# A change to a kernel

A Trainium2 kernel in raw Bass. Each change is traced through the code before it is run; then its result is given, and at the end why.

## The inputs

From the reference program:

~~~python
D_MODEL = 1024
BATCH = 1
SEQ = 512
DEPTH = 1
MEM_LEN = 256
CONV_CH = D_MODEL
CONV_K = 31
DIFF_HEADS = D_MODEL // 128
DIFF_HEAD_DIM = 64
DIFF_V_DIM = 2 * DIFF_HEAD_DIM
DIFF_WIDTH = DIFF_HEADS * DIFF_V_DIM
X_HEADS = 4
X_HEAD_DIM = D_MODEL // X_HEADS
X_WIDTH = X_HEADS * X_HEAD_DIM
N_BRANCH = 3
Q_BLOCK = 128
IN_SIZES = (
    2 * CONV_CH,
    CONV_CH,
    DIFF_WIDTH,
    DIFF_WIDTH,
    DIFF_WIDTH,
    DIFF_WIDTH,
    X_WIDTH,
    X_WIDTH,
    N_BRANCH * D_MODEL,
)
IN_COLS = sum(IN_SIZES)
IN_SPLITS = tuple(int(c) for c in np.cumsum(IN_SIZES)[:-1])
MIX_A = D_MODEL // 2
MIX_B = D_MODEL - MIX_A
CHUNK = 128
A_GROUPS = 4
A_GROUP_DIM = MIX_A // A_GROUPS
B_HEAD_DIM = 64
B_HEADS = MIX_B // B_HEAD_DIM
LORA_W = 64
LORA_A = 64
LORA_G = 160
RWKV_COLS = 3 * MIX_B + LORA_W + LORA_A + LORA_G
IN_COLS_2 = 2 * MIX_A + RWKV_COLS
FFN_HIDDEN = ((8 * D_MODEL + 3 * 256 - 1) // (3 * 256)) * 256
ALPHA = (2 * DEPTH) ** 0.25
LN_EPS = 1e-5
def setup_inputs(seed=0):
    out = dict(first_inputs(seed))
    for name, value in second_inputs(seed + 1).items():
        if name != "x":
            out[name + "_2"] = value
    return out
def setup_inputs(seed=0):
    import zlib
    import numpy as np
    out = dict(_drawn_inputs(seed))
    spreads = {}
    factors = {'mem_norm_g': 8.0,
     'conv_dw_b': 7.106,
     'conv_ln_g': 5.176,
     'conv_ln_b': 31.511,
     'diff_qn_g': 4.538,
     'diff_kn_g': 4.833,
     'lambda_q1': 3.237,
     'lambda_q2': 200.0,
     'diff_subln_g': 4.407,
     'x_qn_g': 8.0,
     'x_kn_g': 8.0,
     'emb_ln_b_2': 2.793,
     'b_ada_2': 4.839,
     'sg_ln_g_2': 29.589,
     'sg_ln_b_2': 64.0,
     'b_s_2': 7.138,
     'w_up_2': 8.0,
     'a0_2': 8.0,
     'a_up_2': 3.065,
     'k_k_2': 182.474,
     'k_a_2': 8.0,
     'r_k_2': 3.428,
     'lnx_g_2': 28.423,
     'lnx_b_2': 64.0,
     'ln1_b_2': 2.82,
     'ln2_b_2': 2.905}
    for name, (base, spread) in spreads.items():
        noise = np.random.default_rng([zlib.crc32(name.encode()), seed]).standard_normal(out[name].shape)
        drawn = base * np.exp(spread * noise) if base else spread * noise
        out[name] = __import__('jax').numpy.asarray(drawn.astype(out[name].dtype))
    for name, factor in factors.items():
        out[name] = (out[name] * factor).astype(out[name].dtype)
    return out
~~~

## The kernel

This version passes the check below. Parts that the changes do not touch are left out, as marked.

~~~python
import itertools
import math
import numpy as np
import concourse.bass as bass
from concourse import mybir
FP32 = mybir.dt.float32
FP32R = mybir.dt.float32r
ACT = mybir.ActivationFunctionType
ALU = mybir.AluOpType
AX = mybir.AxisListType.X
P = 128
D = 1024
S = 512
M = 256
KT = D // P
# ... lines 16 to 65 left out
        for pair in range(KT // 2):
# ... lines 67 to 87 left out
    for half in range(2):
# ... lines 89 to 114 left out
    for half in range(2):
# ... lines 116 to 121 left out
    for half in range(2):
# ... lines 123 to 137 left out
    def up(self, *key):
        self.count += self.step
        if self.counting:
            assert key not in self.value, key
            self.value[key] = self.count
        assert self.value[key] == self.count, key
        return self.sem, self.step
    def at(self, *key):
        return self.sem, self.value.get(key, 1) if self.counting else self.value[key]
# ... lines 147 to 151 left out
    def up(self):
        self.count += 1
        return self.sem, 1
# ... lines 155 to 186 left out
        self.nc, self.at, self.end = nc, at, end
# ... lines 188 to 204 left out
def build(nc, dram, out):
# ... lines 206 to 217 left out
    def ring(aps):
        rings.append(Ring([Place(ap) for ap in aps]))
        return rings[-1]
# ... lines 221 to 285 left out
    x_rows = [second(f"x_rows{t}", [P, D]) for t in range(TT)]
    const_at = second.at
    lora_in = second("lora_in", [P, S])
    gd_T = second("gd_T", [P, 2, S])
    lora_w = second("lora_w", [P, MIX])
    g_up = second("g_up", [P, 2, MIX])
    keep = second("keep", [P, S])
    mask = second("mask", [P, 2 * CHUNK])
    levels = second("levels", [P, 6, CHUNK])
    ident_r = second("ident_r", [P, P], FP32R)
    ident_2 = second("ident_2", [P, CHUNK], FP32R)
    Bw_at = second.at
    Bw = [second(f"Bw{n}", [P, S]) for n in range(2)]
    loose_at = second.at
    here = Map(nc, loose_at, END)
    u_T = here("u_T", [P, FW, S])
    v_sg = here.pair("v_sg", [P, MIX])
    w_s = here("w_s", [P, 4 * P])
    w_sp = here.pair("w_sp", [P, 4 * P])
    rows = [here(f"rows{n}", [P, S]) for n in range(4)]
    here = Map(nc, Bw_at, loose_at)
    wide_mask = here("wide_mask", [P, 2, P])
    wide_levels = here("wide_levels", [P, 6, P])
    here = Map(nc, B_AT, M_AT)
    h2_T = here.pair("h2_T", [P, KT, S])
    here = Map(nc, Y_AT, H_AT)
    y_a = here.pair("y_a", [P, FW, S])
    here = Map(nc, H_AT, B_AT)
    AR = here("AR", [P, FW, 2, S])
    k_T = here("k_T", [P, FW, S])
    v_T = here("v_T", [P, FW, S])
    here, there = Map(nc, B_AT, M_AT), Map(nc, loose_at, END)
    work, tokens = [], []
    for n in range(2):
        LM0, LM1 = there(f"LM{n}a", [P, 2, TT, 3 * CHUNK]), here(f"LM{n}k", [P, 2, TT, 2 * CHUNK])
        V, Y, AL = here(f"V{n}", [P, 8, CHUNK]), here(f"Y{n}", [P, 8, CHUNK]), there(f"AL{n}", [P, 8, 2, CHUNK])
        work.append((LM0, LM1, AL[:, :, 1, :], Y, V, AL))
        tokens.append([(here if n else there)(f"tok{n}{c}", [P, TT, P]) for c in "kv"])
    state_at = there.at
    chunk_state = [(here(f"P_T{n}", [P, NC, CHUNK]), here(f"Z{n}", [P, NC, CHUNK])) for n in range(2)]
    there = Map(nc, state_at, END)
    f_sq, f_a, f_kk = ([scratch[n], None, scratch[n], None] for n in (2, 1, 6))
    f_sq[1], f_a[1], f_kk[1] = (there(f"f_{c}1", [P, S]) for c in ("sq", "a", "kk"))
    f_sq[3], f_a[3], f_kk[3] = scratch[7], here("f_a3", [P, S]), here("f_kk3", [P, S])
    here = Map(nc, H_AT, B_AT)
    y_b = here("y_b", [P, FW, 2, S], FP32R)
    here = Map(nc, H_AT, B_AT)
    h3_T = here.pair("h3_T", [P, KT, S])
    here = Map(nc, const_at, END)
    hidden = [here.pair(f"hidden{n}", [P, S]) for n in range(11)]
    ln_rows = [here(f"ln_rows{n}", [P, S]) for n in range(2)]
    here = Map(nc, B_AT, M_AT)
    hidden += [here.pair(f"hidden{n}", [P, S]) for n in range(11, 19)]
    here = Map(nc, Y_AT, H_AT)
    hidden += [here.pair(f"hidden{n}", [P, S]) for n in range(19, FT)]
    ln_rows += [here(f"ln_rows{n}", [P, S]) for n in range(2, 4)]
    here = Map(nc, H_AT, B_AT)
    last_squares = here("last_squares", [P, D])
    banks = [nc.alloc_psum_tensor(f"bank{n}", [P, 512], FP32) for n in range(8)]
    bank_places = [Place(bank[:, :]) for bank in banks]
    def bank_ring(numbers):
        rings.append(Ring([bank_places[n] for n in numbers]))
        return rings[-1]
# ... lines 349 to 356 stand in the diff
    def place_ring(numbers, extra=()):
        rings.append(Ring([places[n] for n in numbers] + [Place(t[:, :]) for t in extra]))
        return rings[-1]
    conv_gate_ring, sq_ring, conv_r_ring = place_ring((0, 1)), place_ring((2, 3, 4, 6, 7)), place_ring((5,))
    norm_ring, norm_ring_q = place_ring((8, 9, 0, 1)), place_ring((8, 9))
    x_gate_ring, p_ring, merge_ring = place_ring((0, 1, 2, 3)), place_ring((4, 5, 6, 7)), place_ring((8, 9, 10, 0, 1))
    norm_ring_d, d_gate_ring, o_ring = place_ring((0, 1)), place_ring((2, 3)), place_ring((4,))
    last_merge_ring = place_ring((0, 1), late_gates)
    act_ring, modulated_ring = place_ring((0, 1, 2, 3)), place_ring((2, 3, 4))
    sg_ring = place_ring((0, 1, 2, 3))
    s_ring = place_ring((), (*scratch[5:8], *more))
    s_out_ring, product_ring = place_ring((), (scratch[7], scratch[6])), place_ring((), scratch[5:8])
    final_ring = place_ring((), (scratch[7], *scratch[0:4]))
    f_logw, f_wall, f_total, s_sq = scratch[0], scratch[3], scratch[5], scratch[4:6]
    gate_tiles = {2: scratch[0:2], 5: scratch[5:7]}
    def column(name, n=0):
        at = COLUMN_AT[name] + n
        return columns[:, at:at + 1]
    def vector_columns(name, n=KT):
        return columns[:, COLUMN_AT[name]:COLUMN_AT[name] + n]
    small_of, small_at = {}, [0]
    def spot(*key, n=1):
        if key not in small_of:
            assert small_at[0] + n <= 376
            small_of[key] = small[:, small_at[0]:small_at[0] + n]
            small_at[0] += n
        return small_of[key]
    EPS6, EPS5, EPSG, SHIFT = eps[:, 0:1], eps[:, 1:2], eps[:, 2:3], eps[:, 3:4]
    class Mix:
        def __init__(self, part):
            self.part = part
        def __getitem__(self, key):
            lanes, k, tokens = key
            return y_a[self.part][lanes, k, tokens] if k < FW else y_b[lanes, k - FW, self.part, tokens]
    def key_turned_bank(h, c):
        return key_places["xk turned", h][:, cut(c, M)]
    def head_rows(m):
        return slice((m % 2) * HALF, (m % 2 + 1) * HALF)
    def cut(n, size=P):
        return slice(n * size, (n + 1) * size)
    def grid(ap, c=P):
        return ap.rearrange("p (n c) -> p n c", c=c)
    def by_part(ap, part):
        return ap.rearrange("p (n two) c -> p two n c", two=2)[:, part]
    def spread(ap, n):
        return ap.rearrange("p (o c) -> p o c", o=1).broadcast_to([P, n, ap.shape[1]])
    def corner(part):
        return cut(part, CHUNK), cut(part, CHUNK)
    consts = signal("consts_ready")
    pool_own = chain("pool_own")
    act_own = chain("act_own")
    dve_own = chain("dve_own")
    columns_loaded = signal("columns_loaded", 16)
    raw_loaded = [signal(f"raw{n}_loaded", 16) for n in range(RAW)]
    weight_hi, weight_lo, ada_done = signal("weight_hi"), signal("weight_lo"), signal("ada_done")
    weight_lo_pool = signal("weight_lo_pool")
    product = signal("product")
    taken = {"act": signal("taken_act"), "dve": signal("taken_dve")}
    x_loaded = [signal(f"x{t}_loaded", 16) for t in range(TT)]
    mem_loaded = [signal(f"mem{t}_loaded", 16) for t in range(MT)]
    again_loaded = [signal(f"x_again{t}_loaded", 16) for t in range(TT)]
    c_loaded, lam_loaded = signal("c_loaded", 16), signal("lam_loaded", 16)
# ... lines 419 to 424 left out
    turned, turned_hi, turned_lo = signal("turned"), signal("turned_hi"), signal("turned_lo")
    conv_tapped, conv_done = signal("conv_tapped"), signal("conv_done")
    conv_mean, conv_centred = signal("conv_mean"), signal("conv_centred")
    conv_parts, conv_parts_out = signal("conv_parts"), signal("conv_parts_out")
    conv_sq, conv_summed, conv_r = signal("conv_sq"), signal("conv_summed"), signal("conv_r")
# ... lines 430 to 459 left out
        progress.update(hi=0, lo=0)
# ... lines 461 to 482 left out
    def feed_hi(act, count=1):
        for _ in range(count):
            n = progress["hi"]
            if n == len(weights_of):
                return
            progress["hi"] += 1
            u = weights_of[n]
            act.wait_ge(*(weight_scaled.at(u) if plan[u][0][0] == "ffn_out" else raw_loaded[u % RAW].at(u)))
            if n >= SPLIT:
                act.wait_ge(*given_back(weights_of[n - SPLIT]))
            act.activation(parts[n % SPLIT][0][:, :], raw[u % RAW][:, :], ACT.Copy).then_inc(*weight_hi.up(u))
    def lo_ready(u):
        return weight_lo_pool.at(u) if u in by_pool else weight_lo.at(u)
# ... lines 496 to 520 left out
        for half in range(2):
# ... lines 522 to 588 left out
        for half in range(2):
# ... lines 590 to 643 left out
    def feature_unit(pe, label, bank, rhs, width=S, mid=None, ready=None):
# ... lines 645 to 713 left out
        for pair in range(KT // 2):
            pe_turn_pair(pe, what, tiles, g, pair)
    def pe_program(pe):
        pe.wait_ge(*consts.at())
        pe_turn_group(pe, "x", x_in, 0)
        pe_turn_group(pe, "x", x_in, 1)
        for n in range(KT - 1):
            feature_unit(pe, ("conv_b", n), unit_bank(pe, ("conv_b", n)), h_T,
                         ready=(lambda k: turned_lo.at("x", 1, k)) if n == 0 else None)
            feature_unit(pe, ("conv_a", n), unit_bank(pe, ("conv_a", n)), h_T)
            feature_unit(pe, ("conv_gate", n), unit_bank(pe, ("conv_gate", n)), h_T)
            if 2 <= n < 6:
                pe_turn_pair(pe, "mem", mem_in, 0, n - 2)
            feature_unit(pe, ("merge", 0, n), unit_bank(pe, ("merge", 0, n)), h_T,
                         mid=(lambda: pe_conv_mean(pe, n - 1)) if n else None)
        pe_last_tile(pe)
        pe_keys(pe)
        pe_cross(pe)
        pe_differential(pe)
        pe_first_out(pe)
        pe_second_in(pe)
        pe_rwkv(pe)
        pe_second_out(pe)
        pe_ffn(pe)
    def pe_conv_parts(pe, what, bank, tiles, ready, g):
        for j in range(4):
            pe.wait_ge(*ready.at(4 * g + j))
        for j in range(4):
            done = pe.matmul(bank[cut(j, 32), :], ones_all[:, 0:32], tiles(4 * g + j), start=g == 0, stop=g == 1)
        done.then_inc(*conv_parts.up(what, g))
    def pe_conv_total(pe, what, bank):
        pe.wait_ge(*conv_parts_out.at(what))
        return pe.matmul(bank, mean_of_32[:, :], conv_r_ring[what], start=True, stop=True)
    def pe_conv_mean(pe, n):
        if n % 4 == 3:
            bank = stats.take(pe, "mean", conv_normed, KT - 1) if n == 3 else stats["mean"]
            pe_conv_parts(pe, "mean", bank, lambda i: conv[:, i, :], conv_done, n // 4)
    def pe_conv_squares(pe, g):
        bank = square_places.take(pe, "conv_sq", conv_r) if g == 0 else square_places["conv_sq"]
        pe_conv_parts(pe, "squares", bank, lambda i: sq_ring["conv", i], conv_sq, g)
    def pe_key_pair(pe, half, pair, out_banks):
        token_unit(pe, ("xk", half), pair, out_banks, mem_T, lambda t: key_places.take(pe, ("xk", half, t), key_rows, half, t))
    def pe_key_turn(pe, half):
        for t in range(MT):
            pe.wait_ge(*key_rows.at(half, t))
        for h in (2 * half, 2 * half + 1):
            key_places.take(pe, ("xk turned", h), norm_lo, "xk", h, 1)
            for c in range(2):
                for t in range(MT):
                    done = pe.transpose(key_turned_bank(h, c)[:, cut(t)], norm_ring["xk", half, t][:, cut(2 * (h % 2) + c)], ident[:, :])
            done.then_inc(*key_turned.up(h))
    def pe_last_tile(pe):
        n = KT - 1
        def at_merge():
            pe_conv_mean(pe, n - 1)
        feature_unit(pe, ("conv_b", n), unit_bank(pe, ("conv_b", n)), h_T)
        feature_unit(pe, ("conv_a", n), unit_bank(pe, ("conv_a", n)), h_T)
        pe.wait_ge(*turned_lo.at("mem", 0, KT - 1))
        out_banks = []
        for pair in range(KT // 2):
            pe_key_pair(pe, 0, pair, out_banks)
        feature_unit(pe, ("conv_gate", n), unit_bank(pe, ("conv_gate", n)), h_T)
        feature_unit(pe, ("merge", 0, n), unit_bank(pe, ("merge", 0, n)), h_T, mid=at_merge)
    def pe_keys(pe):
        out_banks = []
        for pair in range(KT // 2):
# ... lines 780 to 797 stand in the diff
        if t == 0:
            pe.wait_ge(*norm_lo.at("xq", h, 1))
        for c in range(2):
            done = mm3(pe, bank[:, 0:M], (q_x[h % 2][0][:, c, cut(t)], q_x[h % 2][1][:, c, cut(t)]),
                       (k_x[0][:, 2 * h + c, :], k_x[1][:, 2 * h + c, :]), c == 0, c == 1)
        done.then_inc(*score.up("x", h, t))
    def pe_cross_turn(pe, h, t):
        bank = side.take(pe, ("xt", h, t), p_lo, "x", h, t)
        pe.wait_ge(*mixed.at("x", h, t))
        for j in range(MT):
            done = pe.transpose(bank[:, cut(j)], p_ring["x", h, t][:, cut(j)], ident[:, :])
        done.then_inc(*p_turned.up("x", h, t))
    def pe_cross_value(pe, h, c):
        bank = side.take(pe, ("xo", h, c), o_gated, "x", h, c)
        if c == 0:
            pe.wait_ge(*p_lo.at("x", h, TT - 1))
        cols = cut(2 * h + c)
        for j in range(MT):
            done = mm3(pe, bank, (v_x[0][:, j, cols], v_x[1][:, j, cols]), (p_T[0][:, j, :], p_T[1][:, j, :]), j == 0,
                       j == MT - 1)
        done.then_inc(*value.up("x", h, c))
    def pe_cross(pe):
        def first_scores():
            pe_cross_scores(pe, h - 1, 0)
            pe_cross_scores(pe, h - 1, 1)
        def first_turns():
            pe_cross_turn(pe, h - 1, 0)
            pe_cross_turn(pe, h - 1, 1)
        def query_sum():
            bank = stats.take(pe, ("xq", h), norm_r, "xq", h)
            for c in range(2):
                pe.wait_ge(*norm_sq.at("xq", h, c))
                done = pe.matmul(bank, ones_all[:, :], norm_ring_q["xq", h, c], start=c == 0, stop=c == 1)
            done.then_inc(*norm_sum.up("xq", h))
        def second_value():
            pe_cross_value(pe, h - 1, 1)
        for h in range(X_HEADS):
            if h == 1:
                for d in range(KT):
                    feature_unit(pe, ("proj", 0, d), unit_bank(pe, ("proj", 0, d)), branch,
                                 ready=(lambda k: branch_lo.at("conv", k)) if d == 0 else None)
                pe.wait_ge(*norm_lo.at("xk", X_HEADS - 1, 1))
                pe.wait_ge(*v_lo.at("x", 1, MT - 1))
            later = h > 0
            if h == 0:
                feature_unit(pe, ("x_gate", 0), unit_bank(pe, ("x_gate", 0)), h_T)
            feature_unit(pe, ("xq", 2 * h), unit_bank(pe, ("xq", 2 * h)), h_T, mid=first_scores if later else None)
            if later:
                pe_cross_scores(pe, h - 1, 2)
                pe_cross_scores(pe, h - 1, 3)
            feature_unit(pe, ("xq", 2 * h + 1), unit_bank(pe, ("xq", 2 * h + 1)), h_T, mid=first_turns if later else None)
            if later:
                pe_cross_turn(pe, h - 1, 2)
                pe_cross_turn(pe, h - 1, 3)
            if later:
                feature_unit(pe, ("x_gate", 2 * h), unit_bank(pe, ("x_gate", 2 * h)), h_T, mid=query_sum)
                pe_cross_value(pe, h - 1, 0)
            feature_unit(pe, ("x_gate", 2 * h + 1), unit_bank(pe, ("x_gate", 2 * h + 1)), h_T,
                         mid=second_value if later else query_sum)
        h = X_HEADS
        middle = {0: first_scores, 1: first_turns, 2: lambda: pe_cross_value(pe, h - 1, 0)}
        for step in range(KT + LEAD[1]):
            if step >= LEAD[1]:
# ... lines 861 to 884 left out
        bank = side.take(pe, ("dt", h, t), p_lo, "d", h, t)
# ... lines 886 to 890 left out
        bank = side.take(pe, ("do", h), o_normed, h)
# ... lines 892 to 898 left out
    def pe_diff_sum(pe, h):
        bank = stats.take(pe, ("do", h), o_r, h)
        pe.wait_ge(*o_sq.at(h))
        pe.matmul(bank, ones_all[:, :], o_ring[h], start=True, stop=True).then_inc(*o_sum.up(h))
    def pe_qk_sum(pe, what, h):
        bank = stats.take(pe, (what, h), norm_r, what, h)
# ... lines 905 to 969 left out
        for half in range(2):
# ... lines 971 to 983 left out
        for pair in range(KT // 2):
# ... lines 985 to 1001 left out
    def pe_features(pe, f):
# ... lines 1003 to 1006 left out
        bank = feature_banks(f).take(pe, ("w", f), act_f, f, "log_w")
        pe.matmul(bank, lora_w[0:HALF, cols], lora_in[0:HALF, :], start=True, stop=True).then_inc(*pe_f.up(f, "w"))
        bank = feature_banks(f).take(pe, ("a", f), act_f, f, "a")
        pe.matmul(bank, lora_w[HALF:P, cols], lora_in[HALF:P, :], start=True, stop=True).then_inc(*pe_f.up(f, "a"))
        yield
        bank = stats.take(pe, ("kk", f), dve_f, f, "clamped")
# ... lines 1013 to 1020 left out
    def pe_tokens(pe, f):
        bank = stats.take(pe, ("bonus", f), dve_f, f, "bonus")
# ... lines 1023 to 1035 left out
    def pe_square(pe, bank, lhs, rhs, m, rows, lanes, start=True):
        return pe.matmul(bank[lanes, cut(m, CHUNK)], lhs(m, rows), rhs(m, rows), start=start, stop=start or m == 7)
    def pe_squares(pe, bank, lhs, rhs, start=True, crossed=False, turned=False):
# ... lines 1039 to 1042 left out
    def pe_level(pe, banks, Y, V, table, crossed):
        for m in range(8):
            for part in range(2):
                rows = cut(part ^ crossed, CHUNK)
                x_done = pe_square(pe, banks[0], table(Y), table(V), m, rows, cut(part, CHUNK))
                y_done = pe_square(pe, banks[1], table(V), table(Y), m, rows, cut(1 - part, CHUNK))
# ... lines 1049 to 1112 left out
        pair = [wide.take(pe, ("GH", f, half), (act_c, dve_c)[half], f, "GH", half) for half in range(2)]
# ... lines 1114 to 1124 left out
        pair = [wide.take(pe, ("QP", f, part), dve_c, f, "Q", part) for part in range(2)]
# ... lines 1126 to 1135 left out
        pair = [wide.take(pe, ("ZY", f, part), act_c, f, "y0", part) for part in range(2)]
# ... lines 1137 to 1156 left out
    def pe_states(pe, f):
# ... lines 1158 to 1171 left out
        bank = state_banks(f).take(pe, ("later", f), dve_s, f, "later")
# ... lines 1173 to 1180 left out
        bank = state_banks(f).take(pe, ("mean", f), dve_s, f, "centred")
        pe.wait_ge(*dve_s.at(f, "later"))
        pe.matmul(bank, ones_head[:, :], y0, start=True, stop=True).then_inc(*pe_s.up(f, "mean"))
        yield
        bank = state_banks(f).take(pe, ("var", f), act_s, f, "r")
# ... lines 1186 to 1188 left out
        bank = state_banks(f).take(pe, ("gate", f), dve_s, f, "y")
# ... lines 1190 to 1213 left out
        for half in range(2):
# ... lines 1215 to 1220 left out
        for pair in range(KT // 2 - 1):
# ... lines 1222 to 1285 left out
    def act_norm_root(act, what, h, bank, o, size, width=S):
# ... lines 1287 to 1291 left out
    def act_program(act):
# ... lines 1293 to 1301 left out
        for n in range(KT - 1):
# ... lines 1303 to 1306 left out
            feed_hi(act)
            if n:
                act_conv_out(act, n - 1)
            act_take(act, ("merge", 0, n), y_T[:, n, :], ACT.Sigmoid)
            feed_hi(act)
            if n == 0:
                for t in range(MT):
                    act_square_rows(act, "mem", t, mem_in[t], mem_loaded[t])
                act.wait_ge(*c_loaded.at())
                activate(act, silu_row[:, :], silu_row[:, :], ACT.Silu).then_inc(*silu_row_ready.up())
            if 2 <= n < 6:
                for k in (2 * n - 4, 2 * n - 3):
                    act_turned(act, "mem", mem_T[0], "mem_norm_g", 0, k)
        act_keys(act)
        act_cross(act)
        act_differential(act)
        act_first_out(act)
        act_second_in(act)
        act_rwkv(act)
        act_second_out(act)
        act_ffn(act)
    def act_conv_out(act, n):
        act.wait_ge(*conv_tapped.at(n))
        act.activation(conv[:, n, :], conv_places["conv", n], ACT.Copy).then_inc(*conv_done.up(n))
    def act_keys(act):
        def squares(half):
            for t in range(MT):
                o = norm_ring.take(act, ("xk", half, t), key_turned, 2 * half + 1)
                act.wait_ge(*product.at("xk", half, "tile", t))
                for m in range(2):
                    activate(act, o[:, cut(m, X_DIM)], key_places["xk", half, t][:, cut(m, X_DIM)], ACT.Square,
                             accum=spot("xk", half, "sq", n=4)[:, 2 * t + m:2 * t + m + 1]).then_inc(*act_own.up())
        def root(half):
            act.wait_ge(*act_own.last())
            act_root(act, spot("xk", half, "r", n=4), spot("xk", half, "sq", n=4), spot("xk", half, "ln", n=4), 1.0 / X_DIM, EPS6,
                     key_rooted.up(half))
        def key_hi(half):
            for h in (2 * half, 2 * half + 1):
                act.wait_ge(*key_turned.at(h))
                for c in range(2):
                    activate(act, k_x[0][:, 2 * h + c, :], key_turned_bank(h, c), ACT.Copy, scale=column("x_kn_g", c)).then_inc(
                        *norm_hi.up("xk", h, c))
        def centred_squares(n):
            o = sq_ring.take(act, ("conv", n), conv_parts, "squares", n // 4)
            act.wait_ge(*conv_centred.at(n))
            act.activation(o, conv[:, n, :], ACT.Square).then_inc(*conv_sq.up(n))
        def parts_out(what, bank, *freed):
            o = conv_r_ring.take(act, what, *freed)
            act.wait_ge(*conv_parts.at(what, 1))
            act.activation(o, bank, ACT.Copy).then_inc(*conv_parts_out.up(what))
        def silu(n):
            o = silu_ring.take(act, n, branch_lo, "conv", n)
            act.wait_ge(*conv_normed.at(n))
            activate(act, o, conv[:, n, :], ACT.Silu, bias=column("conv_ln_b", n), scale=column("conv_ln_g", n)).then_inc(
                *conv_silu.up(n))
            if n:
                act_branch_hi(act, "conv", n - 1, silu_ring[n - 1], conv_gated.at(n - 1))
        def values(half):
            for t in range(MT):
                act.wait_ge(*product.at("xv", half, "tile", t))
                act.activation(v_x[0][:, t, cut(half, 512)], value_places["xv", half, t], ACT.Copy).then_inc(*v_hi.up("x", half, t))
        n = KT - 1
        feed_hi(act)
# ... lines 1370 to 1420 stand in the diff
        def exps(h, t):
            o = p_ring.take(act, ("x", h, t), p_turned, "x", h, t)
            act.wait_ge(*top.at("x", h, t))
            activate(act, o[:, 0:M], side["xs", h, t][:, 0:M], ACT.Exp, bias=spot("x", h % 2, t, "top"),
                     accum=spot("x", h % 2, t, "sum")).then_inc(*expd.up("x", h, t))
        def turns(h, t):
            if t == 0 and h > 0:
                act.wait_ge(*value.at("x", h - 1, 1))
            act.wait_ge(*p_turned.at("x", h, t))
            act.activation(p_T[0][:, :, cut(t)], grid(side["xt", h, t][:, 0:M]), ACT.Copy).then_inc(*p_hi.up("x", h, t))
        def squares(h):
            for c in range(2):
                o = norm_ring_q.take(act, ("xq", h, c), norm_lo, "xq", h, c)
                act.wait_ge(*product.at("xq", 2 * h + c))
                act.activation(o, units["xq", 2 * h + c], ACT.Square).then_inc(*norm_sq.up("xq", h, c))
        def query_hi(h):
            for c in range(2):
                if h > 1 and c == 0:
                    act.wait_ge(*score.at("x", h - 2, TT - 1))
                act.wait_ge(*taken["dve"].at("xq", 2 * h + c))
                act.activation(q_x[h % 2][0][:, c, :], norm_ring_q["xq", h, c], ACT.Copy).then_inc(*norm_hi.up("xq", h, c))
        def gate(h, c):
            n = 2 * h + c
            act_take(act, ("x_gate", n), x_gate_ring.take(act, n, branch_lo, "cross", n), ACT.Silu)
        def gated_hi(h, c):
            n = 2 * h + c
            if n == 0:
                act.wait_ge(*product.at("proj", 0, KT - 1))
            act_branch_hi(act, "cross", n, x_gate_ring[n], o_gated.at("x", h, c))
        for h in range(X_HEADS):
            later = h > 0
            if h == 1:
                feed_hi(act, KT)
            if later:
                exps(h - 1, 0)
                exps(h - 1, 1)
            feed_hi(act)
            if later:
                exps(h - 1, 2)
                exps(h - 1, 3)
                turns(h - 1, 0)
                turns(h - 1, 1)
            if h == 0:
                gate(h, 0)
                feed_hi(act)
                exp_table(act)
            feed_hi(act)
            squares(h)
            if later:
                turns(h - 1, 2)
                turns(h - 1, 3)
            act_norm_root(act, "xq", h, stats["xq", h], norm_ring_q["xq", h, 0], X_DIM)
            query_hi(h)
            if later:
                feed_hi(act)
                gate(h, 0)
            if later:
                gated_hi(h - 1, 0)
            feed_hi(act)
            gate(h, 1)
            if later:
                gated_hi(h - 1, 1)
# ... lines 1483 to 1502 left out
    def act_differential(act):
# ... lines 1504 to 1529 left out
        def o_root(h):
            act.wait_ge(*o_sum.at(h))
            act_root(act, o_ring[h], stats["do", h], o_ring[h], 1.0 / P, EPS6, o_r.up(h))
# ... lines 1533 to 1538 left out
        for h in range(HEADS):
# ... lines 1540 to 1547 left out
            act_norm_root(act, "dq", h, stats["dq", h], norm_ring_d["dq", h], HALF)
# ... lines 1549 to 1567 left out
            act_norm_root(act, "dk", h, stats["dk", h], norm_ring_d["dk", h], HALF)
# ... lines 1569 to 1791 left out
        for half in range(2):
# ... lines 1793 to 1804 left out
    def act_ffn(act):
# ... lines 1806 to 1816 left out
        for t in range(TT):
            mean, square = last_spots(t)
            act.wait_ge(*last_mean.at(t))
            activate(act, last_squares[:, :], x_rows[t][:, :], ACT.Square, bias=mean, accum=square).then_inc(*act_own.up())
# ... lines 1821 to 1826 left out
    def dve_rest(dve, o, full, hi, step):
        dve.wait_ge(*step)
        return dve.tensor_tensor(o, full, view(hi), ALU.subtract)
    def dve_turned(dve, what, pair, gain, g, k):
        dve.wait_ge(*turned_hi.at(what, g, k))
        fused(dve, pair[1][:, k, turned_columns(g)], turned_bank(what, g, k), column(gain, k),
              view(pair[0][:, k, turned_columns(g)]), ALU.mult, ALU.subtract).then_inc(*turned_lo.up(what, g, k))
    def dve_root_rows(dve, what, t, source):
        dve.wait_ge(*rooted.at(what, t))
        dve.tensor_scalar(source[:, :], source[:, :], spot(what, "r", t), None, ALU.mult).then_inc(*row_ready.up(what, t))
    def dve_branch_lo(dve, name, n, source):
        dve_rest(dve, branch[1][:, n, :], source, branch[0][:, n, :], branch_hi.at(name, n)).then_inc(*branch_lo.up(name, n))
    def dve_piece_stat(dve, what, t, source, pieces, n):
        found = spot(ROW_SPOT[what], t, "stats", n=6 * pieces)
        dve.bn_stats(found[:, 6 * n:6 * n + 6], source[:, cut(n, 512)]).then_inc(*dve_own.up())
    def dve_row_stat(dve, what, t, source, pieces, done=0):
        found = spot(ROW_SPOT[what], t, "stats", n=6 * pieces)
        for n in range(done, pieces):
            dve_piece_stat(dve, what, t, source, pieces, n)
        dve.wait_ge(*dve_own.last())
        dve.bn_aggr(spot(ROW_SPOT[what], t, "mv", n=2), found).then_inc(*row_stat.up(what, t))
    def dve_row_norm(dve, what, t, source, got):
        dve.wait_ge(*row_root.at(what, t))
        dve.tensor_scalar(source, source, spot(ROW_SPOT[what], t, "mv", n=2)[:, 0:1], spot(ROW_SPOT[what], t, "r"), ALU.subtract,
                          ALU.mult).then_inc(*got)
    def dve_program(dve):
        dve.wait_ge(*columns_loaded.at())
        for t in range(TT):
            dve_root_rows(dve, "x", t, x_in[t])
        for g in range(2):
            for k in range(KT):
                dve_turned(dve, "x", h_T, "norm_g", g, k)
                if k == KT - 1 or g and k == KT // 2:
                    feed_lo(dve)
        for n in range(KT):
            feed_lo(dve)
            dve.wait_ge(*taken["act"].at("conv_b", n))
            dve.wait_ge(*product.at("conv_a", n))
            mult(dve, u_pad[n % 2][:, PAD:PAD + S], units["conv_a", n], conv_gate_ring[n]).then_inc(*taken["dve"].up("conv_a", n))
            if n == 1:
                for t in range(MT):
                    dve_root_rows(dve, "mem", t, mem_in[t])
            dve_taps(dve, n)
        dve_keys(dve)
        dve_cross(dve)
        dve_differential(dve)
        dve_first_out(dve)
        dve_second_in(dve)
        dve_rwkv(dve)
        dve_second_out(dve)
        dve_ffn(dve)
    def dve_taps(dve, n):
        def weight(j):
            return column("conv_dw", j * KT + n)
        u = u_pad[n % 2]
        if n == 0:
            dve.wait_ge(*turned_lo.at("x", 1, KT - 1))
        o = conv_places.take(dve, ("conv", n), conv_done, n)
        dve.wait_ge(*taken["dve"].at("conv_a", n))
        dve.tensor_scalar(o, u[:, 0:S], weight(0), column("conv_dw_b", n), ALU.mult, ALU.add).then_inc(*dve_own.up())
        for j in range(1, CONV_K):
            dve.wait_ge(*dve_own.last())
            done = fused(dve, o, u[:, j:j + S], weight(j), o, ALU.mult, ALU.add)
# ... lines 1890 to 1897 stand in the diff
    def dve_key_rows(dve, half):
        dve.wait_ge(*key_rooted.at(half))
        for t in range(MT):
            for m in range(2):
                r = spot("xk", half, "r", n=4)[:, 2 * t + m:2 * t + m + 1]
                done = dve.tensor_scalar(norm_ring["xk", half, t][:, cut(m, X_DIM)], key_places["xk", half, t][:, cut(m, X_DIM)], r, None,
                                         ALU.mult)
            done.then_inc(*key_rows.up(half, t))
    def dve_key_lo(dve, half):
        for h in (2 * half, 2 * half + 1):
            dve.wait_ge(*norm_hi.at("xk", h, 1))
            for c in range(2):
                fused(dve, k_x[1][:, 2 * h + c, :], key_turned_bank(h, c), column("x_kn_g", c), view(k_x[0][:, 2 * h + c, :]), ALU.mult,
                      ALU.subtract).then_inc(*norm_lo.up("xk", h, c))
    def dve_keys(dve):
        def centre(n):
            if n == 0:
                dve.wait_ge(*conv_mean.at())
            fused(dve, conv[:, n, :], stats["mean"], -1.0 / D, conv[:, n, :], ALU.mult, ALU.add).then_inc(*conv_centred.up(n))
        def normed(n):
            mult(dve, conv[:, n, :], conv[:, n, :], stats["mean"]).then_inc(*conv_normed.up(n))
        def gated(n):
            dve.wait_ge(*conv_silu.at(n))
            mult(dve, silu_ring[n], silu_ring[n], conv_gates[:, n, :]).then_inc(*conv_gated.up(n))
            if n:
                dve_branch_lo(dve, "conv", n - 1, silu_ring[n - 1])
            if n + 2 < KT:
                normed(n + 2)
        def values(half):
            for t in range(MT):
# ... lines 1928 to 1947 stand in the diff
        def tops(h, t):
            dve.wait_ge(*score.at("x", h, t))
            dve.tensor_reduce(spot("x", h % 2, t, "top"), side["xs", h, t][:, 0:M], AX, ALU.max, negate=True).then_inc(
                *top.up("x", h, t))
        def mix(h, t):
            p = p_ring["x", h, t][:, 0:M]
            dve.wait_ge(*expd.at("x", h, t))
            dve.reciprocal(spot("x", h % 2, t, "inverse"), spot("x", h % 2, t, "sum")).then_inc(*dve_own.up())
            dve.wait_ge(*dve_own.last())
            dve.tensor_scalar(p, p, spot("x", h % 2, t, "inverse"), None, ALU.mult).then_inc(*mixed.up("x", h, t))
        def turns(h, t):
            dve_rest(dve, p_T[1][:, :, cut(t)], grid(side["xt", h, t][:, 0:M]), p_T[0][:, :, cut(t)],
                     p_hi.at("x", h, t)).then_inc(*p_lo.up("x", h, t))
        def query_full(h):
            dve.wait_ge(*norm_r.at("xq", h))
            for c in (1, 0):
                fused(dve, norm_ring_q["xq", h, c], units["xq", 2 * h + c], x_gain[:, c:c + 1], norm_ring_q["xq", h, 0], ALU.mult,
                      ALU.mult).then_inc(*taken["dve"].up("xq", 2 * h + c))
        def query_lo(h):
            for c in range(2):
                dve_rest(dve, q_x[h % 2][1][:, c, :], norm_ring_q["xq", h, c], q_x[h % 2][0][:, c, :],
                         norm_hi.at("xq", h, c)).then_inc(*norm_lo.up("xq", h, c))
        def gate(h, c):
            n = 2 * h + c
            dve.wait_ge(*taken["act"].at("x_gate", n))
            dve.wait_ge(*value.at("x", h, c))
            mult(dve, x_gate_ring[n], side["xo", h, c], x_gate_ring[n]).then_inc(*o_gated.up("x", h, c))
        dve.tensor_scalar(x_gain[:, :], vector_columns("x_qn_g", 2), X_DIM ** -0.5, None, ALU.mult).then_inc(*dve_own.up())
        dve.wait_ge(*dve_own.last())
        for h in range(X_HEADS):
            later = h > 0
            if h == 1:
                feed_lo(dve, SPLIT)
                for d in range(KT):
                    feed_lo(dve)
                    dve.wait_ge(*taken["act"].at("merge", 0, d))
                    dve.wait_ge(*product.at("proj", 0, d))
                    mult(dve, y_T[:, d, :], units["proj", 0, d], y_T[:, d, :]).then_inc(*taken["dve"].up("proj", 0, d))
            if later:
                tops(h - 1, 0)
                tops(h - 1, 1)
            feed_lo(dve)
            if later:
                tops(h - 1, 2)
                tops(h - 1, 3)
                for t in range(TT):
                    mix(h - 1, t)
                turns(h - 1, 0)
                turns(h - 1, 1)
            feed_lo(dve)
            if later:
                turns(h - 1, 2)
                turns(h - 1, 3)
            query_full(h)
            feed_lo(dve)
            if later:
                gate(h - 1, 0)
            query_lo(h)
            if later:
                dve_branch_lo(dve, "cross", 2 * h - 2, x_gate_ring[2 * h - 2])
            feed_lo(dve)
            if later:
# ... lines 2010 to 2266 left out
    def dve_features(dve, f):
# ... lines 2268 to 2277 left out
        dve.tensor_tensor(f_logw[:, :], f_total[:, :], f_logw[:, :], ALU.subtract).then_inc(*dve_f.up(f, "before"))
        yield
        dve.wait_ge(*pe_f.at(f, "kk"))
        dve.tensor_scalar(f_sq[f][:, :], stats["kk", f], 1e-24, None, ALU.max).then_inc(*dve_f.up(f, "clamped"))
# ... lines 2282 to 2318 left out
    def dve_tokens(dve, f):
# ... lines 2320 to 2322 left out
        mult(dve, V_f, stats["bonus", f], V_f).then_inc(*dve_f.up(f, "bonus"))
# ... lines 2324 to 2371 left out
    def dve_states(dve, f):
# ... lines 2373 to 2383 left out
        dve.wait_ge(*pe_s.at(f, "mean"))
        fused(dve, y0, state_banks(f)["mean", f], -1.0 / HALF, y0, ALU.mult, ALU.add).then_inc(*dve_s.up(f, "centred"))
# ... lines 2386 to 2402 left out
        for half in range(2):
# ... lines 2404 to 2459 left out
    def dve_last_residual(dve, t, half):
        rows_half, sums = x_rows[t][:, cut(half, 512)], spot(ROW_SPOT["ln2"], t, "stats", n=12)
# ... lines 2462 to 2464 left out
    def dve_last_centred(dve, t):
        sums, (mean, _) = spot(ROW_SPOT["ln2"], t, "stats", n=12), last_spots(t)
        dve.wait_ge(*row_ready.at("x3", t, 1))
        dve.tensor_scalar(mean, sums[:, 0:1], sums[:, 1:2], -1.0 / D, ALU.add, ALU.mult).then_inc(*last_mean.up(t))
        dve.wait_ge(*last_mean.at(t))
        for half in range(2):
            o = final_ring.take(dve, ("ffn", t, half), row_ready, "ln2", t, half)
            fused(dve, o, x_rows[t][:, cut(half, 512)], mean, ln_rows[half][:, :], ALU.add, ALU.mult).then_inc(*moved.up("ffn", t, half))
    def dve_last_rows(dve, t):
        dve.wait_ge(*row_root.at("ln2", t))
        for half in range(2):
# ... lines 2476 to 2481 left out
    for program in programs.values():
# ... lines 2483 to 2523 left out
        at = COLUMN_AT[name]
# ... lines 2525 to 2552 left out
~~~

## The check

Each version is built for the chip and then run in the instruction-level simulator with its race detector on. The run must end, and the outputs must be finite and agree with the reference within bounds. A version can fail by a data race, a semaphore race, a deadlock, NaN or inf, wrong values, a read of memory that it has not written, or a refusal by the build. The simulator fills memory that was never written with NaN and refuses most reads of bytes that still belong to an earlier tile.

## Change 1, to the kernel above

~~~diff
--- before.py
+++ after.py
@@ -349,8 +349,8 @@
     units, stats, side = bank_ring((0, 1, 2)), bank_ring((3,)), bank_ring((4, 5, 6, 7))
     feature_places = bank_ring((4, 5, 6, 7))
     mem_places, key_places = bank_ring((6, 7)), bank_ring((6, 7, 6, 7, 2, 1, 6, 7))
-    value_places, square_places = bank_ring((0, 5, 1, 4)), bank_ring((4,))
-    conv_places, silu_ring = ring([bank[:, :] for bank in banks[4:6]]), ring([bank[:, :] for bank in banks[6:8]])
+    value_places, square_places = bank_ring((0, 5, 1, 6)), bank_ring((4,))
+    conv_places, silu_ring = ring([bank[:, :] for bank in banks[4:6]]), ring([bank[:, :] for bank in (banks[7], banks[4])])
     wide = bank_ring((0, 1, 2, 4, 5, 6, 7))
     half_places, last_places = bank_ring((0, 1, 2, 3)), bank_ring((3, 4, 5, 6, 7, 0, 1, 2))
     places = [Place(t[:, :]) for t in (*scratch, *more)]
@@ -780,18 +780,18 @@
             pe_key_pair(pe, 1, pair, out_banks)
             if pair == 0:
                 pe_key_turn(pe, 0)
-            if pair == 2:
-                pe_conv_mean(pe, KT - 1)
-        pe_conv_total(pe, "mean", stats["mean"]).then_inc(*conv_mean.up())
         for half in range(2):
             out_banks = []
             for pair in range(KT // 2):
                 token_unit(pe, ("xv", half), pair, out_banks, mem_T, lambda t: value_places.take(pe, ("xv", half, t), v_lo, "x", half, t))
                 if half == 0 and pair == 1:
                     pe_key_turn(pe, 1)
-                if half == 0 and pair in (1, 2):
-                    pe_conv_squares(pe, pair - 1)
-                if half == 0 and pair == 3:
+                    pe_conv_mean(pe, KT - 1)
+                if half == 0 and pair == 2:
+                    pe_conv_total(pe, "mean", stats["mean"]).then_inc(*conv_mean.up())
+                if half == 1 and pair < 2:
+                    pe_conv_squares(pe, pair)
+                if half == 1 and pair == 2:
                     pe_conv_total(pe, "squares", square_places["conv_sq"]).then_inc(*conv_summed.up())
     def pe_cross_scores(pe, h, t):
         bank = side.take(pe, ("xs", h, t), expd, "x", h, t)
@@ -1370,51 +1370,48 @@
         act_take(act, ("conv_b", n), conv_gate_ring.take(act, n, taken["dve"], "conv_a", n), ACT.Sigmoid)
         feed_hi(act)
         feed_hi(act)
-        act_conv_out(act, n - 1)
         feed_hi(act)
         feed_hi(act)
         feed_hi(act)
         squares(0)
         root(0)
+        act_conv_out(act, n - 1)
         act_take(act, ("conv_gate", n), conv_gates[:, n, :], ACT.Silu)
         feed_hi(act)
         act_take(act, ("merge", 0, n), y_T[:, n, :], ACT.Sigmoid)
         feed_hi(act)
         feed_hi(act)
         key_hi(0)
+        feed_hi(act)
+        feed_hi(act)
+        squares(1)
+        feed_hi(act)
+        root(1)
+        feed_hi(act)
         act_conv_out(act, n)
+        key_hi(1)
         feed_hi(act)
         parts_out("mean", stats["mean"], conv_mean)
         feed_hi(act)
-        for n in range(2):
+        for n in range(4):
             centred_squares(n)
         feed_hi(act)
-        squares(1)
-        root(1)
+        values(0)
+        for n in range(4, KT):
+            centred_squares(n)
         feed_hi(act)
-        centred_squares(2)
-        centred_squares(3)
-        key_hi(1)
+        parts_out("squares", square_places["conv_sq"], conv_summed)
         feed_hi(act)
-        centred_squares(4)
-        centred_squares(5)
-        feed_hi(act)
-        centred_squares(6)
-        centred_squares(7)
-        parts_out("squares", square_places["conv_sq"], conv_summed)
         r = conv_r_ring.take(act, 0, conv_normed, KT - 1)
         act.wait_ge(*conv_summed.at())
         act.wait_ge(*conv_centred.at(KT - 1))
         act_root(act, stats["mean"], square_places["conv_sq"], r, 1.0 / D, EPS5, conv_r.up())
-        feed_hi(act)
-        values(0)
-        feed_hi(act)
         act.wait_ge(*norm_lo.at("xk", X_HEADS - 1, 1))
         for n in range(KT):
             silu(n)
-            if n < 3:
+            if n < 2:
                 feed_hi(act)
-            if n == 5:
+            if n == 3:
                 values(1)
         act_branch_hi(act, "conv", KT - 1, silu_ring[KT - 1], conv_gated.at(KT - 1))
     def act_cross(act):
@@ -1890,8 +1887,10 @@
             done.then_inc(*(dve_own.up() if j < CONV_K - 1 else conv_tapped.up(n)))
             if j in (7, 15, 23):
                 feed_lo(dve)
+            if n == KT - 1 and j == 4:
+                dve_key_rows(dve, 0)
             if n == KT - 1 and j == 20:
-                dve_key_rows(dve, 0)
+                dve_key_lo(dve, 0)
             if j == 24 and 2 <= n < 6:
                 for k in (2 * n - 4, 2 * n - 3):
                     dve_turned(dve, "mem", mem_T, "mem_norm_g", 0, k)
@@ -1928,20 +1927,17 @@
                 dve_rest(dve, v_x[1][:, t, cut(half, 512)], value_places["xv", half, t], v_x[0][:, t, cut(half, 512)],
                          v_hi.at("x", half, t)).then_inc(*v_lo.up("x", half, t))
         feed_lo(dve, 13)
-        dve_key_lo(dve, 0)
-        for n in range(5):
+        dve_key_rows(dve, 1)
+        dve_key_lo(dve, 1)
+        for n in range(KT):
             centre(n)
-        dve_key_rows(dve, 1)
-        for n in range(5, KT):
-            centre(n)
-        dve_key_lo(dve, 1)
+        values(0)
         dve.wait_ge(*conv_r.at())
         normed(0)
         normed(1)
-        values(0)
         for n in range(KT):
             gated(n)
-            if n == 5:
+            if n == 3:
                 values(1)
         dve_branch_lo(dve, "conv", KT - 1, silu_ring[KT - 1])
     def dve_cross(dve):
~~~

### Trace

1. Hunks in order.
- Rings: `value_places` goes from banks (0,5,1,4) to (0,5,1,6). `silu_ring` goes from banks 6,7 to 7,4.
- `pe_keys`: `pe_conv_mean(KT - 1)` moves from xk half 1, pair 2 to after xv half 0, pair 1. The mean total goes after xv half 0 pair 2, the squares after xv half 1 pairs 0 and 1, and their total after pair 2.
- `act_keys`: `act_conv_out(6)` follows `root(0)`. `squares(1)` and `root(1)` precede `act_conv_out(7)`. `values`, the centred squares and the feeds are reordered.
- `dve_taps`: for n=7, `dve_key_rows(0)` is at j=4 and `dve_key_lo(0)` at j=20.
- `dve_keys`: rows 1 and lo 1 come before all centres. `values(0)` comes before `conv_r`, and `values(1)` comes at n=3.

2. Feed counts. PE weights from conv_b 7 on are: conv_b 1, conv_a 2, xk0 3-6, conv_gate 7, merge 8, xk1 9-12, xv0 13-16, xv1 17-20. The old ACT code has 20 feeds, counting the one before the conv_b take. The new code has one before conv_b, five before `squares(0)`, one after conv_gate, two after merge, two after `key_hi(0)`, and then one each after `squares(1)`, `root(1)`, `key_hi(1)`, `parts_out` mean, centred 0-3, centred 4-7 and `parts_out` squares, and two in silu. That is also 20, so no weight is lost.

3. Lead of the hi feed. The take of conv_gate 7 (weight 7) follows only six feeds and waits for its product. Weight 7 must therefore be fed by feed 6 at the latest, so the lead L is at least 1. Feed 13 delivers weight 14 or later, and weight 13 comes with feed 12 or earlier.

4. Key banks. `key_places` hands out xk(0,0)=6, xk(0,1)=7, xk(1,0)=6, xk(1,1)=7, turned 0=2, turned 1=1, turned 2=6, turned 3=7. xk(1,t) takes its bank after `key_rows.at(0, t)`. Units 28 to 31 sit in banks 1,2,0,1, so turned 1 waits for the ACT take of merge 7, which precedes `key_hi(0)`. The key banks keep their chains.

5. Are the new members of the value and silu rings safe? xv(1,1) in bank 6 follows turned 2 through the shared `bank_places`. The silu ring has places of its own. Its bank 7 is covered by ACT's `act.wait_ge(*norm_lo.at("xk", X_HEADS - 1, 1))`. Its bank 4 was last the squares bank: silu(1) waits `conv_normed.at(1)`, which follows DVE's wait on `conv_r`, raised by the root that reads bank 4. Both additions hold.

6. Squares in bank 4 against conv 6 in bank 4. `pe_conv_squares(0)` waits `conv_sq` 0-3. These follow the centres, which follow `conv_mean`, whose part g=1 waits `conv_done` 4-7. The bank is empty by then.

7. xv(0,1) in bank 5. `conv_places` is `ring([bank[:, :] for bank in banks[4:6]])`, and `ring` builds fresh `Place` objects. `value_places` uses `bank_places`. A value take therefore names no conv occupant. Conv 7 is the eighth occupant of a two-place ring, so it is in bank 5: DVE writes it in 31 taps, and ACT reads it in `act.activation(conv[:, n, :], conv_places["conv", n], ACT.Copy)`. What keeps PE off bank 5 until that read is complete?

8. In the old order, `pe_conv_mean(pe, KT - 1)` at xk1 pair 2 ran `pe.wait_ge(*ready.at(4 * g + j))` with ready=`conv_done` and g=1. PE therefore waited for `conv_done` of 7 before any xv matmul. In the new order that call stands after xv half 0 pair 1. The body of `token_unit` is left out; its calls per pair, with one `out_banks` list per half, accumulate over pairs, so both value banks are taken and first written at pair 0 (weight 13).

9. PE waits between the start of the xk1 loop and weight 13: `key_rows(0,t)`, raised by DVE inside taps 7 at j=4; the take waits of turned 0 and 1; weight lo, and hi through it; and the places of banks 0 and 5. `key_rows(0)` precedes taps 5 to 30. Weight 13's hi comes with feed 12 or earlier. On ACT the order is `squares(1)`, feed 12, `root(1)`, feed 13, `act_conv_out(7)`. Neither implies `conv_done` 7.

10. Could the lo weight supply the order? The `feed_lo` body and `by_pool` are left out. If DVE makes weight 13's lo after the taps, that orders the DVE writes only. The ACT read of bank 5 comes later on ACT and gives PE nothing. `pe_key_turn(pe, 1)` and the mean come only after pair 1. No printed line restores the wait.

11. The overlap is real. `squares(1)` needs the xk1 tiles, so PE has finished weight 12 and can run weight 13 into bank 5 while ACT is still at `root(1)`. The Trainium skill's PSUM page states that two engines on one bank and quadrant must be kept apart by a semaphore, and that the hardware does not arbitrate. Here a TensorE write also replaces conv 7 before it has been copied.

12. A deadlock by the earlier DVE waits? `dve_key_rows(0)` at j=4 needs xk0's product, hence lo of weights 5 and 6. `dve_key_lo(0)` at j=20 waits `key_hi(0)`, behind conv_gate 7, merge 7 and weight 9. DVE's feeds are 3+28+1=32 at j=4, so weight 4 if the pool entries are counted, and weight 6 at j=20. If DVE makes the lo of 5 to 9, this stops. If the pool makes them, it does not. In the passing code `feed_lo(dve, 13)` runs up to weight 20 before `key_rows(1)`, while PE stalls after weight 14 for that signal, so the pool seems to make at least part of this stretch. Which weights is unseen, so this remains open.

13. Remaining places. The sq ring has five places: conv 5 waits squares part 0, which comes after weight 17, whose hi came by feed 16. `parts_out("squares")` needs part 1 after weight 18, fed by feed 17. The squares total needs weight 19, fed by feed 18 before ACT waits `conv_summed`. `values(0)` needs weight 16, fed by feed 15. No cycle appears here.

14. Weighing. The unordered pair in bank 5, PE's xv(0,1) write against the conv 7 read (and possibly its taps), follows from the printed waits on every schedule. The deadlock of step 12 depends on unseen lines and is the main rival; wrong values would be a result of the same race. The forecast is a data race in PSUM bank 5.

Verdict before the run: it fails with a data race (chance of passing: 12 in 100).

### Result

The version failed with a data race.

~~~text
PsumBankConflict: PSUM bank conflict (core 0): PE WRITE(bank5) and the earlier DVE WRITE(bank5) both use PSUM bank 5, partitions 0-31, and nothing orders them: the earlier instruction is DVE instruction #283 and engine PE is only synchronized with DVE instructions through #267.
Prior Instruction I-3799 : DVE TensorScalarPtr wait:S[dve_own]>=230 out=[dt.float32@bank5_set:[[512, 128], [1, 512]]] in=[dt.float32@conv_in1_91_set+20:[[542, 128], [1, 512]], dt.float32@columns_70_set+337:[[418, 128], [1, 1]], dt.float32@bank5_set:[[512, 128], [1, 512]]] op0=AluOpType.mult reverse0=False op1=AluOpType.add reverse1=False apply_transpose=False is_tensor_scalar_addr=False is_scalar_tensor_tensor=True is_tensor_tensor_scan=False negate_second_output=False  update:S[dve_own]++1
Current Instruction I-7725 :  PE Matmult wait:S[turned_lo]>=14 out=[dt.float32@bank5_set:[[512, 128], [1, 512]]] in=[dt.float32r@weight1_hi_55_set:[[1024, 128], [1, 512]], dt.float32r@mem_T_hi_94_set+128:[[2048, 128], [1, 128]]] start_tensor_calc=True stop_tensor_calc=False tile_size=(128, 128) tile_position=(0, 0) 
~~~

## Trying a fix

Steps 7 to 9 found this. The PE write in bank 5 is xv(0,1); the DVE write is tap j=20 of conv 7, since `dve_own` 230 is 7*30+20. PE's sync with DVE ends at #267, before #283. With bank 1 second and bank 5 third in `value_places`, the first conv 7 successor comes after `pe_conv_mean(pe, KT - 1)`.

~~~diff
--- before.py
+++ after.py
@@ -350,5 +350,5 @@
     feature_places = bank_ring((4, 5, 6, 7))
     mem_places, key_places = bank_ring((6, 7)), bank_ring((6, 7, 6, 7, 2, 1, 6, 7))
-    value_places, square_places = bank_ring((0, 5, 1, 6)), bank_ring((4,))
+    value_places, square_places = bank_ring((0, 1, 5, 6)), bank_ring((4,))
     conv_places, silu_ring = ring([bank[:, :] for bank in banks[4:6]]), ring([bank[:, :] for bank in (banks[7], banks[4])])
     wide = bank_ring((0, 1, 2, 4, 5, 6, 7))
~~~

xv(0,1) now follows turned 1 in bank 1 through their shared place and waits for `norm_lo` of key 1, raised by `dve_key_lo(0)` at j=20, which needs only weights up to 9. xv(1,0) enters bank 5 after PE has waited for `conv_done` 7. The next unit in bank 1 now waits for `v_lo` of xv(0,1), an earlier release. The main risk is another deadlock or race, likely in the unseen weight feeds, that this conflict hid; it weighs less than the closed order. Chance of passing: 77 in 100.

The patched version passed the check.

The run confirms that the simulator finds no race or deadlock in the patched version; it was not run on a chip. The patch cures the fault by placing conv 7's first successor behind PE's existing wait. It gives up one overlap: xv(0,1) can no longer start before `dve_key_lo(0)`, at j=20 of conv 7's taps. Apart from the order of the value banks, the change stays whole. In the code, that xv(0,1) is taken at pair 0 rests on the left-out `token_unit`.

## Why change 1 failed

The deciding rule is that two engines may not use one PSUM bank and quadrant unordered; it is in the message and on the Trainium skill's PSUM page. Before the change, `pe_conv_mean(pe, KT - 1)` stood ahead of all xv matmuls, and its wait on `conv_done` protected conv 7's bank. A chip could be harmed: collisions are not arbitrated, and PE can overwrite an accumulating tile (not run).

The trace in hindsight. The forecast of a data race in bank 5 was right. Step 8 decided it: the moved mean call carried PE's only printed wait for tile 7.

Step 11 dwelt on ACT's copy, while the message names a DVE tap, which step 14 had as "possibly its taps"; the missing wait is the same. Step 8 rested on the left-out `token_unit` for the first write at pair 0; the message agrees, since the PE matmul has `start_tensor_calc=True` and reads `mem_T_hi` at offset 128, which is token tile 1 of the first k. Step 10's doubt, whether weight 13's lo orders the taps, is settled: PE's order behind DVE ended before the tap named. Step 12's deadlock doubt is settled for the simulator: the patched version keeps `dve_key_rows` at j=4 and `dve_key_lo` at j=20 and ends.

To carry over. When a wait-bearing call such as `pe_conv_mean` moves later on its engine, list what now runs before it, and check those writes against every ring that covers the same PSUM banks with separate `Place` objects.
